# A change to a kernel

A Trainium2 kernel in Tile for eight cores. Each change is traced through the code before it is run; then its result is given, and at the end why.

## The inputs

From the reference program:

~~~python
D_MODEL = 1024
BATCH = 1
SEQ = 1024
DEPTH = 1
HEAD_DIM = 64
ATTN_HEADS = D_MODEL // 2 // HEAD_DIM
RWKV_HEADS = D_MODEL // 2 // HEAD_DIM
ATTN_WIDTH = ATTN_HEADS * HEAD_DIM
RWKV_WIDTH = RWKV_HEADS * HEAD_DIM
ATTN_BRANCHES = ((128, 1), (512, 4), (2048, 16))
DECAY_LORA = 64
AAA_LORA = 64
GATE_LORA = 128
RWKV_PROJ = 3 * RWKV_WIDTH + DECAY_LORA + AAA_LORA + GATE_LORA
IN_PROJ = 3 * ATTN_WIDTH + RWKV_PROJ
D_FF = 4 * D_MODEL
NORM_EPS = 1e-6
GN_EPS = HEAD_DIM * 1e-5
NEG_INF = -1e30
kernel_name = 'hybrid_dilated_attn_rwkv7_encoder'
_first_inputs = setup_float32
~~~

The reference program's inputs, by name, type and shape, before any split over the cores:

~~~text
x: bfloat16 [1, 1024, 1024]
ln1_g: bfloat16 [1, 1024]
w_in: bfloat16 [1, 1024, 3328]
q_norm_g: bfloat16 [1, 64]
k_norm_g: bfloat16 [1, 64]
tshift_prev: bfloat16 [1, 1792]
tshift_next: bfloat16 [1, 1792]
rwkv_w0: bfloat16 [1, 2, 512]
rwkv_w2: bfloat16 [1, 2, 64, 512]
rwkv_a0: bfloat16 [1, 2, 512]
rwkv_a2: bfloat16 [1, 2, 64, 512]
rwkv_g2: bfloat16 [1, 128, 512]
rwkv_k_k: bfloat16 [1, 512]
rwkv_k_a: bfloat16 [1, 512]
rwkv_r_k: bfloat16 [1, 8, 64]
rwkv_gn_w: bfloat16 [1, 512]
rwkv_gn_b: bfloat16 [1, 512]
w_out: bfloat16 [1, 1024, 1024]
ln2_g: bfloat16 [1, 1024]
w_up: bfloat16 [1, 1024, 4096]
w_down: bfloat16 [1, 4096, 1024]
~~~

## The kernel

This version passes the check below. Parts that the changes do not touch are left out, as marked.

~~~python
import numpy as np
import ml_dtypes
import concourse.bass as bass
import concourse.tile as tile
from concourse import mybir
from concourse.kernels.custom_comms.mesh import tile_mesh_allgather_device, tile_mesh_alltoall_device
DT = mybir.dt
BF, F32 = DT.bfloat16, DT.float32
AF = mybir.ActivationFunctionType
ALU = mybir.AluOpType
AX = mybir.AxisListType
GROUPS = [list(range(8))]
ALL = ("core_a", "core_b", "hbm")
DECAY = float(np.exp(-0.5))
W = 144
NEG = -1e30
def input_shard_spec():
    return {
        "rwkv_w0": (None, None, ALL),
        "rwkv_w2": (None, None, None, ALL),
        "rwkv_a0": (None, None, ALL),
        "rwkv_a2": (None, None, None, ALL),
# ... lines 23 to 29 left out
def _bf(a):
    return np.ascontiguousarray(np.asarray(a, np.float32)).astype(ml_dtypes.bfloat16)
def _tables():
    i64 = np.arange(64)
    ident = np.eye(128)
# ... lines 35 to 47 left out
    i2 = np.vstack([np.eye(64), np.eye(64)])
# ... lines 49 to 57 left out
        lo = 0 if h == 0 else 112
# ... lines 59 to 63 left out
    L = np.where(Cn > 0, np.log(np.maximum(Cn, 1)), NEG)
# ... lines 65 to 68 left out
def kernel(tc, ins, outs):
    from contextlib import ExitStack
    nc = tc.nc
    V, S, G, PE = nc.vector, nc.scalar, nc.gpsimd, nc.tensor
# ... lines 73 to 77 left out
    NOSYNC = mybir.DependencyInfo(mybir.DependencyClass.NoSync, mybir.DependencyReason.DATA)
    SYNC = mybir.DependencyInfo(mybir.DependencyClass.Sync, mybir.DependencyReason.DATA)
    def after(m, q, kind=NOSYNC):
        tc.add_manual_dep(m.ins, q.ins.name, kind, reason="order")
        return m
    last_pe = [None]
    def phases(*groups):
        prev = []
        for g in groups:
            dr = None
            if prev:
                dr = PE.drain()
                for q in prev:
                    after(dr, q)
            cur = []
            for th in g:
                m = th()
                last_pe[0] = m
                if dr is not None:
                    after(m, dr)
                cur.append(m)
            prev = cur
    H = (slice(0, 64), slice(64, 128))
    al = slice(0, 128)
    with ExitStack() as st:
# ... lines 103 to 105 left out
        ma = mst.enter_context(tc.sbuf_pool(name="midA", bufs=1))
# ... lines 107 to 109 left out
        def bk(name, shape=(128, 512), dt=F32):
            return pk.tile(list(shape), dt, name=name, tag="bk")
        def pa(tag, name, shape, dt=F32):
            return pk.tile(list(shape), dt, name=name, tag=tag, bufs=1)
        cb = cp.tile([128, cb_np.shape[1]], BF, name="cb")
        nc.scalar.dma_start(out=cb[:, 0:128], in_=cb_d[:, 0:128])
        xv = ins["x"][0].rearrange("(j p) d -> p j d", p=128)
        xt = [ep.tile([128, 1024], BF, name=f"x{j}") for j in range(8)]
        nc.scalar.dma_start(out=xt[0][:], in_=xv[:, 0, :])
        g1 = cp.tile([128, 16], BF, name="g1")
        nc.scalar.dma_start(out=g1[:, 0:8], in_=ins["ln1_g"][0].rearrange("(k p) -> p k", p=128))
        cols = cp.tile([128, 16], BF, name="cols")
        V.memset(cols[:], 0.0)
        tsv = (ins["tshift_prev"][0], ins["tshift_next"][0])
        colL = cp.tile([128, 4], BF, name="colL")
        for i in range(2):
            nc.scalar.dma_start(out=colL[:, 2 * i:2 * i + 2], in_=tsv[i][1536:1792].rearrange("(a p) -> p a", p=128))
        wi = wp.tile([128, 8, 640], BF, name="wi", tag="wi")
# ... lines 128 to 130 left out
        x_sb = cp.tile([128, 1024], BF, name="x_sb")
        nc.sync.dma_start(out=x_sb[:], in_=ins["x"][0][bass.ds(pid * 128, 128)])
        xe = ep.tile([2, 1024], BF, name="xe")
        em = ep.tile([2, 1], BF, name="em")
# ... lines 135 to 137 left out
        def hcol(dst, base):
            return nc.sync.dma_start(out=wi[:, :, dst:dst + 64], in_=wv[:, :, bass.ds(pid * 64 + base, 64)])
# ... lines 140 to 148 left out
        w2a = cp.tile([64, 2, 64], BF, name="w2a")
        w0r = cp.tile([1, 128], BF, name="w0r")
        a2t = cp.tile([128, 2, 64], BF, name="a2t")
# ... lines 152 to 158 left out
        bias = ma.tile([128, 2240], BF, name="bias")
        ident = cb[:, 0:128]
# ... lines 161 to 164 left out
        i2 = cb[:, 960:1024]
        ones = cb[:, 1024:1152]
        eps = cp.tile([128, 4], F32, name="eps")
# ... lines 168 to 170 left out
        colf = cp.tile([128, 16], F32, name="colf")
        c0 = cp.tile([128, 4], F32, name="c0")
        diag = cp.tile([128, 4, 3, 128], BF, name="diag")
        last_sig = [None]
        def act_l(m):
            if last_sig[0] is not None:
                after(m, last_sig[0])
            return m
        def rsqrt(out, in_, tmp, scale, e):
            n = out.shape[0]
            act_l(S.activation(tmp, in_, AF.Ln, bias=eps[0:n, e:e + 1], scale=scale))
            return act_l(S.activation(out, tmp, AF.Exp, scale=-0.5))
# ... lines 183 to 195 left out
        E = mybir.EngineType
        man = ExitStack()
        man.enter_context(tc.manual_schedule(engines={E.PE, E.Activation, E.DVE, E.Pool}))
        NE = "natural_log_exp_and_others"
        g1f = ep.tile([128, 8], F32, name="g1f")
        ss = ep.tile([128, 3, 2], F32, name="ss")
        V.memset(ss[:, 0, :], 1.0)
        hl = ep.tile([128, 2, 2], BF, name="hl")
        mine = ep.tile([128, 258], BF, name="mine")
        lora = ma.tile([128, 8, 258], BF, name="lora", tag="lora")
        junk = ep.tile([128, 1024], BF, name="junk")
        junkE = ep.tile([2, 1024], F32, name="junkE")
        xTo = ep.tile([128, 8, 130], BF, name="xTo")
        xT = wp.tile([128, 8, 1024], BF, name="xT", tag="xT")
        rstdB = ma.tile([128, 1024], F32, name="rstdB")
        tags = ("so", "sx", "pT", "op")
        tp_ = [[bk(f"tp0{i}", (128, 2, 512), BF) for i in range(4)], None]
        def xtr(j):
            if j == 4:
                tp_[1] = [pa(tags[i], f"tp1{i}", (128, 2, 512), BF) for i in range(4)]
            for k in range(8):
                PE.transpose(tp_[j // 4][k // 2][:, k % 2, 128 * (j % 4):128 * (j % 4) + 128], xt[j][:, 128 * k:128 * k + 128], ident)
        def xev(half):
            for k in range(8):
                o = xT[:, k, 512 * half:512 + 512 * half]
                i = tp_[half][k // 2][:, k % 2, :]
                if k % 3 == 2:
                    S.activation(o, i, AF.Copy, scale=g1f[:, k:k + 1])
                else:
                    V.tensor_scalar(out=o, in0=i, scalar1=g1f[:, k:k + 1], scalar2=None, op0=ALU.mult)
# ... lines 226 to 240 left out
        V.tensor_scalar(out=ss[0:2, 2, 1:2], in0=ss[0:2, 2, 1:2], scalar1=em[:], scalar2=None, op0=ALU.mult)
        V.tensor_copy(hl[:, 0, :], ss[:, 2, :])
        V.tensor_tensor(out=hl[:, 1, :], in0=ss[:, 2, :], in1=hl[:, 0, :], op=ALU.subtract)
# ... lines 244 to 256 left out
        rbS = ep.tile([128, 130], F32, name="rbS")
        S.copy(rbS[:], rbo[:])
        uL = ep.tile([128, 2, 130], BF, name="uL")
        V.tensor_tensor(out=uL[:], in0=lps[:], in1=rbS[:].unsqueeze(1).to_broadcast([128, 2, 130]), op=ALU.mult)
# ... lines 261 to 271 left out
        after(nc.sync.dma_start(out=cb[:, 128:], in_=cb_d[:, 128:]), msg, SYNC)
        after(hcol(512, 0), msg, SYNC)
        after(hcol(576, 512), msg, SYNC)
        after(nc.sync.dma_start(out=bias[:], in_=b_d[bass.ds(pid, 1)].rearrange("a p f -> (a p) f")), msg, SYNC)
# ... lines 276 to 278 left out
        g2t = cp.tile([128, 64], BF, name="g2t")
        G.dma_start(out=g2t[:], in_=ins["rwkv_g2"][0])
        gnb = cp.tile([128, 2, 64], BF, name="gnb")
# ... lines 282 to 290 left out
        def proj(c, name, hh, tag=None):
            ps = pa(tag, f"{name}{hh}", (128, 512)) if tag else bk(f"{name}{hh}")
            for k in range(8):
                PE.matmul(ps[:], wi[:, k, c:c + 128], xT[:, k, 512 * hh:512 + 512 * hh], start=(k == 0), stop=(k == 7))
            return ps
        U = {}
        def evac_u(g, ps, hh):
            V.tensor_tensor(out=U[g][:, 1 + 512 * hh:513 + 512 * hh], in0=ps[:], in1=rstdB[:, 512 * hh:512 + 512 * hh], op=ALU.mult)
        def proj_u(g, c, hh, tag=None):
            if hh == 0:
                U[g] = ma.tile([128, 1026], BF, name=f"U{g}")
                V.memset(U[g][:, 0:1], 0.0)
                V.memset(U[g][:, 1025:1026], 0.0)
            return proj(c, f"pj{g}", hh, tag)
# ... lines 305 to 315 left out
        oneka = cp.tile([128, 1], F32, name="oneka")
        V.tensor_scalar(out=oneka[:], in0=colf[:, 10:11], scalar1=-1.0, scalar2=1.0, op0=ALU.mult, op1=ALU.add)
        def shift(g, rows, name, M=128):
            ts = [bk(f"{name}{hh}") for hh in range(2)]
            for hh in range(2):
                for i, o in ((0, 1), (1, 0), (2, 2)):
                    PE.matmul(ts[hh][0:M, :], diag[rows, g, i, 0:M], U[g][rows, o + 512 * hh:o + 512 * hh + 512], start=(i == 0), stop=(i == 2))
            return ts
# ... lines 324 to 327 left out
        sig = ma.tile([128, 8, 128], BF, name="sig", tag="sig")
        af = ma.tile([128, 1024], BF, name="af", tag="af")
# ... lines 330 to 343 left out
        for lp, w in ((li, 0), (le, 1)):
            for q in range(2):
                for b in range(4):
                    for d in range(2):
                        PE.matmul(lp[q][H[d], 128 * b:128 * b + 128], sig[:, 4 * q + b, 64 * d:64 * d + 64], tri[:, d, 128 * w:128 * w + 128], start=True, stop=True)
        k_ps = shift(2, H[1], "k_ps")
        kr = ma.tile([128, 1024], BF, name="kr", tag="kr")
        sq = ma.tile([64, 1024], BF, name="sq", tag="sq")
        ff = ma.tile([128, 1024], BF, name="ff", tag="ff")
        kt = ma.tile([128, 1024], BF, name="kt")
        for q in range(2):
            V.tensor_scalar(out=hv(kr, q), in0=k_ps[q][:], scalar1=colf[:, 9:10], scalar2=None, op0=ALU.mult)
            V.tensor_tensor(out=hv(sq, q), in0=hv(kr, q)[0:64], in1=hv(kr, q)[0:64], op=ALU.mult)
            G.tensor_scalar(out=hv(ff, q), in0=hv(af, q), scalar1=colf[:, 10:11], scalar2=oneka[:], op0=ALU.mult, op1=ALU.add)
        eL = ma.tile([128, 1024], BF, name="eL", tag="eL")
        eN = ma.tile([128, 1024], BF, name="eN", tag="eN")
        eP = ma.tile([128, 1024], BF, name="eP", tag="eP")
        eh = ma.tile([128, 16], F32, name="eh")
        for q in range(2):
            act_l(S.activation(hv(eP, q), le[q][:], AF.Exp, scale=-DECAY))
            act_l(S.activation(hv(eN, q), li[q][:], AF.Exp, scale=DECAY))
        for q in range(2):
            act_l(S.activation(hv(eL, q), li[q][:], AF.Exp, scale=-DECAY))
        for q in range(2):
            lc = li[q][:].rearrange("p (c t) -> p c t", c=8)
            act_l(S.activation(eh[0:64, 8 * q:8 * q + 8], lc[0:64, :, 63], AF.Exp, scale=-DECAY))
            act_l(S.activation(eh[64:128, 8 * q:8 * q + 8], lc[64:128, :, 0], AF.Exp, scale=-DECAY))
        for q in range(2):
            V.tensor_tensor(out=hv(kt, q), in0=k_ps[q][:], in1=hv(ff, q), op=ALU.mult)
        evac_u(3, proj_u(3, 384, 0), 0)
        sk = bk("sk", (128, 8))
        for b in range(8):
            PE.matmul(sk[:, b:b + 1], sq[:, 128 * b:128 * b + 128], ones[0:64, 0:1], start=True, stop=True)
        rnt = ma.tile([128, 8], F32, name="rnt")
        rnc = ma.tile([128, 8], BF, name="rnc")
        rsqrt(rnc[:], sk[:], rnt[:], 1.0, 1)
        pj31 = proj_u(3, 384, 1, "sx")
        rk_ = [bk("rk0", (128, 4, 128)), bk("rk1", (128, 4, 128))]
        for b in range(8):
            PE.matmul(rk_[b // 4][:, b % 4, :], rnc[:, b:b + 1].to_broadcast([128, 128]), ident, start=True, stop=True)
        pq = [proj(512, "pjqk", q, ("so", "op")[q]) for q in range(2)]
        c8 = lambda a: a.rearrange("p (c t) -> p c t", c=8)
        cq = lambda q: slice(8 * q, 8 * q + 8)
        AR = ma.tile([128, 16, 2, 64], BF, name="AR")
        kk = ma.tile([128, 1024], BF, name="kk", tag="bA")
        bb = ma.tile([128, 1024], BF, name="bb", tag="bB")
        be = ma.tile([128, 16, 64], BF, name="be")
        ka = ma.tile([128, 16, 64], BF, name="ka")
        rkt = ma.tile([128, 1024], BF, name="rkt")
        for q in range(2):
            G.tensor_tensor(out=ka[:, cq(q), :], in0=c8(hv(kt, q)), in1=c8(hv(eN, q)), op=ALU.mult)
        for q in range(2):
            V.tensor_tensor(out=hv(kk, q), in0=hv(kr, q), in1=rk_[q][:].rearrange("p a b -> p (a b)"), op=ALU.mult)
            V.tensor_tensor(out=AR[:, cq(q), 0, :], in0=c8(hv(kk, q)), in1=c8(hv(eP, q)), op=ALU.mult)
            V.tensor_tensor(out=hv(bb, q), in0=hv(kk, q), in1=hv(af, q), op=ALU.mult)
            V.tensor_tensor(out=be[:, cq(q), :], in0=c8(hv(bb, q)), in1=c8(hv(eN, q)), op=ALU.mult)
# ... lines 400 to 403 left out
        def prod(name, lhs, rhs, n=64, c0_=0, add=None):
            h = 512 // n
            ts = [bk(f"{name}_{i}", [128, h, n]) for i in range(2)]
            def mm(i, d, c):
                cc = c0_ + i * h + c
                r = []
                ext = add is not None and i == 1
                r.append(lambda: PE.matmul(ts[i][H[d], c, :], lhs(d, cc), rhs(d, cc), start=True, stop=not ext))
                if ext:
                    r.append(lambda: PE.matmul(ts[i][H[d], c, :], ident[H[d], H[d]], add(d, cc), start=False, stop=True))
                return r
            A = [f for c in range(h) for i, d in ((0, 0), (1, 1)) for f in mm(i, d, c)]
            B = [f for c in range(h) for i, d in ((0, 1), (1, 0)) for f in mm(i, d, c)]
            return ts, A, B
        def tprod(name, src):
            ts = [bk(f"{name}_{i}", [128, 8, 64], BF) for i in range(2)]
            def mm(i, d, c):
                return lambda: PE.transpose(ts[i][H[d], c, :], src(d, 8 * i + c), ident[H[d], H[d]])
            return ts, [mm(i, d, c) for c in range(8) for i, d in ((0, 0), (1, 1))], [mm(i, d, c) for c in range(8) for i, d in ((0, 1), (1, 0))]
        def go(*ps):
            phases([f for p in ps for f in p[1]], [f for p in ps for f in p[2]])
            return [p[0] for p in ps]
        def vcopy(dst, ts, h=8):
            V.tensor_copy(dst[:, 0:h, :], ts[0][:])
            S.copy(dst[:, h:2 * h, :], ts[1][:])
        V2 = ma.tile([128, 16, 64], BF, name="V2")
        Ab = mp.tile([128, 16, 128], BF, name="Ab")
        Ak = ma.tile([128, 16, 128], BF, name="Ak", tag="lora")
        RR = mp.tile([128, 16, 2, 64], BF, name="RR")
        bt = ma.tile([128, 16, 64], BF, name="bt", tag="af")
        kT_ = ma.tile([128, 16, 64], BF, name="kT_", tag="eP")
        Bm = ma.tile([128, 16, 64], BF, name="Bm", tag="sig")
        TT = ma.tile([128, 16, 64], BF, name="TT0", tag="eN")
        qraw = ma.tile([128, 1024], F32, name="qraw")
        rS = mp.tile([128, 1024], BF, name="rS")
        gt = mp.tile([128, 8, 64], BF, name="gt")
        e2 = ma.tile([128, 16], F32, name="e2")
        cat = cp.tile([128, 1024], BF, name="cat")
        mA = maskA.unsqueeze(1).to_broadcast([128, 4, 128])
        mAh = lambda u: maskA[:, 64 * u:64 * u + 64].unsqueeze(1).to_broadcast([128, 8, 64])
        mB = maskB.unsqueeze(1).to_broadcast([128, 8, 64])
        ARr = lambda d, c: AR[H[d], c].rearrange("p a t -> p (a t)")
        at_ = lambda d, c: AR[H[d], c, 0, :]
        be_ = lambda d, c: be[H[d], c, :]
        Pn = lambda d, c: Bm[H[d], c, :]
        Pt = lambda d, c: Ab[H[d], c, 0:64]
        def qkevac(q, ps):
            V.tensor_tensor(out=hv(qraw, q), in0=ps[:], in1=rstdB[:, 512 * q:512 + 512 * q], op=ALU.mult)
        wo = wp.tile([128, 8, 1024], BF, name="wo")
        wuA = [wp.tile([128, 8, 512], BF, name=f"wu{q}") for q in range(5)]
        wuv = ins["w_up"][0].rearrange("(k p) n -> p k n", p=128)
        after(nc.sync.dma_start(out=wo[0:64], in_=ins["w_out"][0, 0:512].rearrange("(r p) n -> p r n", p=64)), zm, SYNC)
        after(nc.sync.dma_start(out=wo[64:128], in_=ins["w_out"][0, 512:1024].rearrange("(r p) n -> p r n", p=64)), zm, SYNC)
# ... lines 457 to 459 left out
        qsq = tp.tile([128, 1024], BF, name="qsq")
        qrn = tp.tile([128, 1024], F32, name="qrn")
        qT = tp.tile([64, 4, 256], BF, name="qT")
        kT = tp.tile([64, 4, 256], BF, name="kT")
        vown = tp.tile([128, 8, 64], BF, name="vown")
        voth = tp.tile([72, 8, 2, 64], BF, name="voth")
        qkg = cp.tile([64, 3], F32, name="qkg")
        (abt, bmt) = go(prod("ab", be_, at_), prod("bm", at_, be_))
        qkevac(0, pq[0])
        S.activation(hv(qsq, 0), hv(qraw, 0), AF.Square)
        evac_u(3, pj31, 1)
        qkevac(1, pq[1])
        S.activation(hv(qsq, 1), hv(qraw, 1), AF.Square)
        V.tensor_tensor(out=Ab[:, 0:8, 0:64], in0=abt[0][:], in1=mAh(0), op=ALU.mult)
        V.tensor_tensor(out=Bm[:, 0:8, :], in0=bmt[0][:], in1=mB, op=ALU.mult)
        V.tensor_tensor(out=Ab[:, 8:16, 0:64], in0=abt[1][:], in1=mAh(0), op=ALU.mult)
        V.tensor_tensor(out=Bm[:, 8:16, :], in0=bmt[1][:], in1=mB, op=ALU.mult)
        r_ps = [pa("pT", "r_ps0", (128, 512)), pa("sx", "r_ps1", (128, 512))]
        wb = [r_ps[1]]
        def warm(n):
            for _ in range(n):
                PE.matmul(wb[-1][:, 256:512], ident, cb[:, 320:576], start=True, stop=True)
        warm(6)
        sqk = [pa("so", "sqk0", (128, 512)), pa("op", "sqk1", (128, 512))]
        for q in range(2):
            for i, o in ((0, 1), (1, 0), (2, 2)):
                PE.matmul(r_ps[q][:], diag[H[0], 2, i, :], U[2][H[0], o + 512 * q:o + 512 * q + 512], start=(i == 0), stop=(i == 2))
            S.copy(hv(rS, q), r_ps[q][:])
            G.tensor_tensor(out=AR[:, cq(q), 1, :], in0=c8(hv(rS, q)), in1=c8(hv(eL, q)), op=ALU.mult)
            PE.matmul(sqk[q][:], onesbd, hv(qsq, q), start=True, stop=True)
        for q in range(2):
            G.tensor_tensor(out=hv(rkt, q), in0=hv(rS, q), in1=hv(kt, q), op=ALU.mult)
            rsqrt(hv(qrn, q), sqk[q][:], hv(qrn, q), 1.0 / 64, 0)
        V.tensor_copy(qkg[:, 0:2], cols[0:64, 12:14])
        V.tensor_scalar(out=qkg[:, 2:3], in0=qkg[:, 0:1], scalar1=qkg[:, 1:2], scalar2=0.125, op0=ALU.mult, op1=ALU.mult)
        def qkT(hh):
            pv = lambda a, b: a.rearrange("p (s r) -> p s r", r=4)[b, 128 * hh:128 * hh + 128, :]
            o = lambda t: t[:, :, 128 * hh:128 * hh + 128].rearrange("p r s -> p s r")
            V.tensor_tensor(out=o(kT), in0=pv(qraw, H[1]), in1=pv(qrn, H[1]), op=ALU.mult)
            V.scalar_tensor_tensor(out=o(qT), in0=pv(qraw, H[0]), scalar=qkg[:, 2:3], in1=pv(qrn, H[0]), op0=ALU.mult, op1=ALU.mult)
        t5 = wp.tile([128, 8, 640], BF, name="wu5", tag="wi")
        nc.sync.dma_start(out=t5[:, :, 0:512], in_=wuv[:, :, 2560:3072])
        t67 = wp.tile([128, 8, 1024], BF, name="wu67", tag="xT")
        nc.sync.dma_start(out=t67[:], in_=wuv[:, :, 3072:4096])
        wu.extend([lambda k, q: t5[:, k, 128 * q:128 * q + 128], lambda k, q: t67[:, k, 128 * q:128 * q + 128], lambda k, q: t67[:, k, 512 + 128 * q:640 + 128 * q]])
        def ev_tr(ts, dst):
            V.tensor_copy(dst[:, 0:8, :], ts[0][:])
            S.copy(dst[:, 8:16, :], ts[1][:])
        def p_ak(q):
            return prod(f"ak{q}", lambda d, c: ka[H[d], c, :], ARr, n=128, c0_=8 * q)
        def ev_ak(q, ts):
            for i in range(2):
                o = Ak[:, 8 * q + 4 * i:8 * q + 4 * i + 4, :]
                S.copy(o, ts[i][:])
                G.tensor_tensor(out=o, in0=o, in1=mA, op=ALU.mult)
        vcS = mp.tile([128, 8, 64], BF, name="vcS")
        def v_mm():
            vc = pa("op", "vc", (128, 8, 64))
            for b in range(8):
                for i, o in ((0, 1), (1, 0), (2, 2)):
                    PE.matmul(vc[:, b, :], U[3][0:64, o + 128 * b:o + 128 * b + 128], diag[0:64, 3, i, 0:64], start=(i == 0), stop=(i == 2))
            return vc
        def v_ev(vc):
            S.copy(vcS[:], vc[:])
            for d in range(2):
                for u in range(2):
                    G.tensor_copy(V2[H[d], u:16:2, :], vcS[H[u], :, :])
        gw = {}
        def gate0():
            bon_ps = pa("op", "bon", (128, 8))
            for b in range(8):
                PE.matmul(bon_ps[:, b:b + 1], rkt[:, 128 * b:128 * b + 128], cols[:, 11:12], start=True, stop=True)
            gw["bon"] = mp.tile([128, 8], F32, name="bon")
            V.tensor_copy(gw["bon"][:], bon_ps[:])
        def gate2():
            pre = mp.tile([128, 8, 64], F32, name="pre")
            G.tensor_tensor(out=pre[:], in0=vcS[:], in1=gw["bon"][:].unsqueeze(2).to_broadcast([128, 8, 64]), op=ALU.mult)
            gw[0] = gwg = mp.tile([128, 8, 64], BF, name="gwg")
            G.tensor_tensor(out=gwg[:], in0=gt[:], in1=gnb[:, 0:1, :].to_broadcast([128, 8, 64]), op=ALU.mult)
            gw[1] = preb = mp.tile([128, 8, 64], BF, name="preb")
            G.tensor_tensor(out=preb[:], in0=pre[:], in1=gnb[:, 1:2, :].to_broadcast([128, 8, 64]), op=ALU.add)
            G.tensor_tensor(out=preb[:], in0=preb[:], in1=gt[:], op=ALU.mult)
        b_own = bias[:, 0:512].rearrange("p (h f) -> p h f", h=2)
        b_oth = bias[:, 512:2240].rearrange("p (h d f) -> p h d f", h=2, d=6)
        lsum = tp.tile([128, 8], F32, name="lsum")
        on = tp.tile([128, 8, 64], BF, name="on")
        W_, banks = {}, {}
        others = lambda r: [q for q in range(4) if q != r]
        def scores(i):
            sx = pa("sx", f"sx{i}", [128, 432])
            r, h = divmod(i, 2)
            lo_ = 0 if h == 0 else 112
            so = pa("so", f"so{i}", [128, 512])
            wb.append(so)
            qq = qT[:, r, 128 * h:128 * h + 128]
            PE.matmul(so[:, 0:256], qq, kT[:, r, :], start=True, stop=True)
            for u, q in enumerate(others(r)):
                PE.matmul(sx[:, W * u:W * u + W], qq, kT[:, q, lo_:lo_ + W], start=True, stop=True)
            W_["s", i] = so, sx
        def softmax(i):
            r, h = divmod(i, 2)
            so, sx = W_["s", i]
            sb = t2.tile([128, 688], F32, name=f"sb{i}", tag="sb")
            mx = t2.tile([128, 3], F32, name=f"mx{i}", tag="mx")
            V.tensor_tensor_reduce(out=sb[:, 0:256], in0=so[:, 0:256], in1=b_own[:, h, :], scale=1.0, scalar=-3e38, op0=ALU.add, op1=ALU.max, accum_out=mx[:, 0:1])
            W_["sb", i] = sb, mx
        def softmax2(i):
            r, h = divmod(i, 2)
            so, sx = W_["s", i]
            sb, mx = W_["sb", i]
            V.tensor_tensor_reduce(out=sb[:, 256:688], in0=sx[:, 0:432], in1=b_oth[:, h, 3 - r:6 - r, :].rearrange("p d f -> p (d f)"), scale=1.0, scalar=-3e38, op0=ALU.add, op1=ALU.max, accum_out=mx[:, 1:2])
            V.tensor_scalar(out=mx[:, 2:3], in0=mx[:, 0:1], scalar1=mx[:, 1:2], scalar2=-1.0, op0=ALU.max, op1=ALU.mult)
        def sexp(i):
            sb, mx = W_["sb", i]
            pe_ = t2.tile([128, 688], BF, name=f"pe{i}", tag="pe")
            act_l(S.activation(pe_[:], sb[:], AF.Exp, bias=mx[:, 2:3], accum_out=lsum[:, i:i + 1]))
            W_["pe", i] = pe_
        def ptr(i, u):
            pe_ = W_["pe", i]
            if u == 0:
                W_["pT", i] = pa("pT", f"pT{i}", [128, 8, 128], BF)
                for b in range(2):
                    PE.transpose(W_["pT", i][:, b, :], pe_[:, 128 * b:128 * b + 128], ident)
            for b in ((0, 1), (2, 3, 4, 5))[u]:
                PE.transpose(W_["pT", i][0:72, 2 + b, :], pe_[:, 256 + 72 * b:256 + 72 * b + 72], ident)
        def ptev(i):
            pT = W_["pT", i]
            pts = t2.tile([128, 8, 128], BF, name=f"pts{i}", tag="pts")
            S.copy(pts[:, 0:2, :], pT[:, 0:2, :])
            V.tensor_copy(pts[0:72, 2:8, :], pT[0:72, 2:8, :])
            W_["pts", i] = pts
        def pv_(i):
            r, h = divmod(i, 2)
            pts = W_["pts", i]
            banks[i] = pa("op", f"o{i}", [128, 64])
            op_ = banks[i][:]
            for b in range(2):
                PE.matmul(op_, pts[:, b, :], vown[:, 2 * r + b, :], start=(b == 0), stop=False)
            for b in range(6):
                PE.matmul(op_, pts[0:72, 2 + b, :], voth[:, 2 * others(r)[b // 2] + h, b % 2, :], start=False, stop=(b == 5))
        def onev(i):
            op_ = banks[i][:]
            rl = t2.tile([128, 1], F32, name=f"rl{i}", tag="rl")
            V.reciprocal(rl[:], lsum[:, i:i + 1])
            S.activation(on[:, i, :], op_, AF.Copy, scale=rl[:])
        def o_tr(h):
            oT_ = W_["oT", h] = pa("pT", f"oT{h}", [128, 4, 128], BF)
            for r in range(4):
                PE.transpose(oT_[0:64, r, :], on[:, 2 * r + h, :], ident)
        def o_ev(h):
            V.tensor_copy(cat[0:64, 512 * h:512 * h + 512].rearrange("c (p r) -> c r p", r=4), W_["oT", h][0:64, :, :])
        V.memset(e2[:], 0.0)
        def tt(lev):
            oT, Pk = TT, Pn
            return prod(f"tt{lev}", Pk, lambda d, c: oT[H[d], c, :])
        def ttev(lev, ts):
            t = ma.tile([128, 16, 64], BF, name=f"TT{lev + 1}", tag=("eL", "eN")[lev % 2])
            for u in range(2):
                V.tensor_tensor(out=t[:, 8 * u:8 * u + 8, :], in0=ts[u][:], in1=TT[:, 8 * u:8 * u + 8, :], op=ALU.add)
            return t
        def newP(lev):
            return ma.tile([128, 16, 64], BF, name=f"P{lev}", tag=("bA", "bB")[lev % 2])
        def evPT(lev, ts):
            t = mp.tile([128, 16, 64], BF, name=f"PT{lev}", tag="PT", bufs=2)
            S.copy(t[:, 0:8, :], ts[0][:])
            V.tensor_copy(t[:, 8:16, :], ts[1][:])
            return lambda d, c: t[H[d], c, :]
        of = lambda t: lambda d, c: t[H[d], c, :]
        tsP, tsT = go(prod("p0", Pt, Pn), prod("pt0", Pn, Pt))
        P = newP(0)
        vcopy(P[:], tsP)
        V.tensor_tensor(out=TT[:], in0=i2.unsqueeze(1).to_broadcast([128, 16, 64]), in1=Ab[:, :, 0:64], op=ALU.subtract)
        Pt = evPT(0, tsT)
        Pn = of(P)
        gps_ = pa("sx", "g_ps", (128, 8, 64))
        for b in range(8):
            PE.matmul(gps_[:, b, :], lora[:, b, 128:256], g2t[:], start=True, stop=True)
        S.copy(gt[:], gps_[:])
        vo_ps = pa("pT", "vo", [128, 8, 64], BF)
        vx_ps = pa("so", "vx", [72, 16, 64], BF)
        uv = U[3][64:128, 1:1025].rearrange("p (s r) -> p s r", r=4)
        for r in range(4):
            for h in range(2):
                i = 2 * r + h
                PE.transpose(vo_ps[:, i, :], uv[:, 128 * h:128 * h + 128, r], ident[64:128, 64:128])
                for b in range(2):
                    s0_ = (0 if h == 0 else 112) + 72 * b
                    PE.transpose(vx_ps[:, 2 * i + b, :], uv[:, s0_:s0_ + 72, r], ident[64:128, 64:128])
        S.copy(vown[:], vo_ps[:])
        qkT(0)
        p_bt = lambda: tprod("trbt", be_)
        p_kt = lambda: tprod("trkt", lambda d, c: ka[H[d], c, :])
        second = [lambda: [prod("pt1", Pn, Pt), tprod("trat", at_)], lambda: [prod("pt2", Pn, Pt), p_ak(0)],
                  lambda: [prod("pt3", Pn, Pt), p_ak(1)], lambda: [p_bt(), p_kt()]]
        for lev in range(5):
            i = lev - 1
            nxt = prod(f"p{lev + 1}", Pt, Pn) if lev < 4 else prod("akv", lambda d, c: Ak[H[d], c, 0:64], lambda d, c: V2[H[d], c, :])
            tsTT, tsP = go(tt(lev), nxt)
            if lev > 1:
                ptr(i - 1, 0)
                ptr(i - 1, 1)
            TT = ttev(lev, tsTT)
            if lev == 4:
                S.copy(RR[:, 0:8, 1, :], tsP[0][:])
                S.copy(RR[:, 8:16, 1, :], tsP[1][:])
                ptev(i - 1)
                scores(i)
                warm(3)
                pv_(i - 1)
                softmax(i)
                softmax2(i)
                (tsr,) = go(prod("ar", be_, lambda d, c: AR[H[d], c, 1, :]))
                V.tensor_tensor(out=Ab[:, 0:8, 64:128], in0=tsr[0][:], in1=mAh(1), op=ALU.mult)
                S.copy(Ab[:, 8:16, 64:128], tsr[1][:])
                G.tensor_tensor(out=Ab[:, 8:16, 64:128], in0=Ab[:, 8:16, 64:128], in1=mAh(1), op=ALU.mult)
                onev(i - 1)
                sexp(i)
                scores(4)
                warm(2)
                softmax(4)
                softmax2(4)
                break
            P = newP(lev + 1)
            S.copy(P[:, 0:8, :], tsP[0][:])
            S.copy(P[:, 8:16, :], tsP[1][:])
            tsA, tsB = go(*second[lev]())
            if lev > 1:
                ptev(i - 1)
            if i >= 0:
                scores(i)
            if lev == 0:
                vc = v_mm()
            if lev > 1:
                pv_(i - 1)
            if lev < 3:
                Pt = evPT(lev + 1, tsA)
            Pn = of(P)
            if lev == 0:
                ev_tr(tsB, RR[:, :, 0, :])
                v_ev(vc)
                V.tensor_copy(voth[:].rearrange("p a c b -> p (a c) b"), vx_ps[:])
                qkT(1)
            elif lev < 3:
                ev_ak(lev - 1, tsB)
            else:
                ev_tr(tsA, bt[:])
                ev_tr(tsB, kT_[:])
            if i >= 0:
                softmax(i)
                softmax2(i)
            if lev > 1:
                onev(i - 1)
            if i >= 0:
                sexp(i)
                warm(1)
        V.tensor_tensor(out=e2[0:64, 0:15], in0=eh[0:64, 0:15], in1=eh[0:64, 1:16], op=ALU.mult)
        V.tensor_tensor(out=e2[64:128, 1:16], in0=eh[64:128, 1:16], in1=eh[64:128, 0:15], op=ALU.mult)
        Xn = mp.tile([128, 16, 128], BF, name="Xn")
        tsx = go(*[prod(f"x{q}", lambda d, c: TT[H[d], c, :], lambda d, c: RR[H[d], c].rearrange("p a t -> p (a t)"), n=128, c0_=8 * q) for q in range(2)])
        ptr(3, 0)
        ptr(3, 1)
        for q in range(2):
            V.tensor_scalar_mul(Xn[:, 8 * q:8 * q + 4, :], tsx[q][0][:], -1.0)
            S.activation(Xn[:, 8 * q + 4:8 * q + 8, :], tsx[q][1][:], AF.Copy, scale=-1.0)
        sexp(4)
        ptev(3)
        warm(2)
        MT = ma.tile([128, 16, 64], BF, name="MT", tag="sq")
        (ts,) = go(prod("mt", lambda d, c: Xn[H[d], c, 0:64], lambda d, c: bt[H[d], c, :]))
        for u in range(2):
            V.tensor_tensor(out=MT[:, 8 * u:8 * u + 8, :], in0=ts[u][:], in1=i2.unsqueeze(1).to_broadcast([128, 8, 64]), op=ALU.add)
        pv_(3)
        onev(3)
        gps = [bk(f"gps{i}", [128, 8, 64]) for i in range(2)]
        opened = {}
        def into(key, *a, **kw):
            m = PE.matmul(*a, start=key not in opened, skip_group_check=True, **kw)
            if key in opened:
                after(m, opened[key])
            else:
                opened[key] = m
            return m
        def gmm(i, d, c):
            o = gps[i][H[d], c, :]
            cc = 8 * i + c
            if cc == (15 if d == 0 else 0):
                return []
            stop = cc == (0 if d == 0 else 15)
            return [lambda: into(("g", i, d), o, kT_[H[d], cc, :], V2[H[d], cc, :], stop=False),
                    lambda: into(("g", i, d), o, bt[H[d], cc, :], Xn[H[d], cc, 64:128], stop=stop)]
        phases([f for c in range(8) for i, d in ((0, 0), (1, 1)) for f in gmm(i, d, c)],
               [f for c in range(8) for i, d in ((0, 1), (1, 0)) for f in gmm(i, d, c)])
        Hs = ma.tile([128, 16, 64], BF, name="Hs", tag="ff")
        V.memset(Hs[0:64, 0, :], 0.0)
        V.memset(Hs[64:128, 15, :], 0.0)
        QT = ma.tile([128, 16, 64], BF, name="QT", tag="kr")
        def ymm(u):
            for c in (2 * u, 2 * u + 1):
                o = W_["yp"][64 * (c % 2):64 * (c % 2) + 64, c // 2, :]
                into(("y", c % 2), o, Ak[:, c, 64:128], V2[:, c, :], stop=False)
                into(("y", c % 2), o, Ab[:, c, 64:128], Xn[:, c, 64:128], stop=False)
        from functools import partial as F
        T0, T1, TE = (lambda i: F(ptr, i, 0)), (lambda i: F(ptr, i, 1)), (lambda i: F(ptev, i))
        SC, SA, SB, PV, ON, Y = [(lambda fn: lambda i: F(fn, i))(fn) for fn in (scores, softmax, softmax2, pv_, onev, ymm)]
        def q_mm(u):
            if u == 0:
                W_["q"] = prod("qt", lambda d, c: Xn[H[d], c, 0:64], lambda d, c: Ab[H[d], c, 64:128])
                phases(W_["q"][1])
            else:
                phases([], W_["q"][2])
        def q_ev(u):
            V.tensor_tensor(out=QT[:, 8 * u:8 * u + 8, :], in0=W_["q"][0][u][:], in1=AR[:, 8 * u:8 * u + 8, 1, :], op=ALU.add)
            if u:
                W_["yp"] = bk("yp", [128, 8, 64])
        SE, WM = (lambda i: F(sexp, i)), F(warm, 1)
        steps = [[F(gate0), T0(4), T1(4)], [TE(4), SC(5)], [SA(5), PV(4)], [SB(5), ON(4), SE(5), F(q_mm, 0)], [F(q_mm, 1), WM, F(gate2)],
                 [T0(5), F(q_ev, 0)], [T1(5), TE(5), SC(6)], [SA(6), PV(5), F(q_ev, 1)], [SB(6), ON(5), SE(6), Y(0)], [Y(1), Y(2)],
                 [T0(6), Y(3)], [T1(6), TE(6), SC(7)], [SA(7), PV(6), Y(4)], [SB(7), ON(6), SE(7), Y(5)], [Y(6), Y(7), F(o_tr, 0)]]
        for s in range(0, 15):
            for d in range(2):
                c = s if d == 0 else 15 - s
                n = c + 1 if d == 0 else c - 1
                g = gps[c // 8][H[d], c % 8, :]
                if s:
                    PE.matmul(g, MT[H[d], c, :], Hs[H[d], c, :], start=False, stop=True, skip_group_check=True)
                if d == 0:
                    V.tensor_scalar_mul(Hs[H[d], n, :], g, e2[H[d], c:c + 1])
                else:
                    S.activation(Hs[H[d], n, :], g, AF.Copy, scale=e2[H[d], c:c + 1])
            for f in steps[s]:
                f()
        o_ev(0)
        ptr(7, 0)
        ptr(7, 1)
        ptev(7)
        yp = W_["yp"]
        for s in range(16):
            c = (7 - s // 2) if s % 2 == 0 else (8 + s // 2)
            o = yp[64 * (c % 2):64 * (c % 2) + 64, c // 2, :]
            PE.matmul(o, QT[:, c, :], Hs[:, c, :], start=False, stop=True, skip_group_check=True)
        pv_(7)
        st8 = mp.tile([128, 6, 8], F32, name="st8")
        ysq = mp.tile([128, 8, 64], F32, name="ysq", tag="fB")
        yc = mp.tile([128, 8, 64], BF, name="yc")
        yg = mp.tile([128, 8, 64], BF, name="yg")
        yb = mp.tile([128, 8, 64], BF, name="yb")
        S.activation(ysq[:], yp[:], AF.Square)
        onev(7)
        V.reduce_sum(st8[:, 0, :], yp[:], axis=AX.X)
        V.reduce_sum(st8[:, 3, :], ysq[:], axis=AX.X)
        V.tensor_scalar_mul(st8[:, 1, :], st8[:, 0, :], 1.0 / 64)
        V.tensor_tensor(out=st8[:, 2, :], in0=st8[:, 0, :], in1=st8[:, 1, :], op=ALU.mult)
        V.tensor_tensor(out=st8[:, 3, :], in0=st8[:, 3, :], in1=st8[:, 2, :], op=ALU.subtract)
        V.tensor_scalar_max(st8[:, 3, :], st8[:, 3, :], 0.0)
        rsqrt(st8[:, 5, :], st8[:, 3, :], st8[:, 4, :], 1.0 / 64, 2)
        o_tr(1)
        wb.append(pa("op", "idle", (128, 512)))
        warm(16)
        V.tensor_tensor(out=yc[:], in0=yp[:], in1=st8[:, 1, :].unsqueeze(2).to_broadcast([128, 8, 64]), op=ALU.subtract)
        V.tensor_tensor(out=yg[:], in0=yc[:], in1=gw[0][:], op=ALU.mult)
        o_ev(1)
        yT = [pa(("so", "sx")[u], f"yT{u}", [128, 512], BF) for u in range(2)]
        for u in range(2):
            hs = slice(4 * u, 4 * u + 4)
            V.tensor_tensor(out=yg[:, hs, :], in0=yg[:, hs, :], in1=st8[:, 5, hs].unsqueeze(2).to_broadcast([128, 4, 64]), op=ALU.mult)
            V.tensor_tensor(out=yb[:, hs, :], in0=yg[:, hs, :], in1=gw[1][:, hs, :], op=ALU.add)
            for b in range(4):
                PE.transpose(yT[u][64:128, 128 * b:128 * b + 128], yb[:, 4 * u + b, :], ident)
            (S.copy, V.tensor_copy)[u](cat[64:128, 512 * u:512 * u + 512], yT[u][64:128, :])
        warm(18)
        man.close()
        catr = cp.tile([128, 8, 128], BF, name="catr")
        tile_mesh_alltoall_device(tc, catr[:], cat[:].rearrange("p (s f) -> p s f", s=8), replica_groups=GROUPS)
        mst.close()
        with tc.sbuf_pool(name="mlp", bufs=1) as lp_:
            wd = [lp_.tile([128, 4, 1024], BF, name=f"wd{q}") for q in range(8)]
            wdv = ins["w_down"][0].rearrange("(k p) n -> p k n", p=128)
            x2p = [pa(t, f"x2p{t}", (128, 512)) for t in ("so", "sx")]
            g2f = lp_.tile([128, 8], BF, name="g2f")
            V.tensor_copy(g2f[:], g1[:, 8:16])
            for hh in range(2):
                for r in range(8):
                    om = PE.matmul(x2p[hh][:], catr[:, r, :], wo[:, r, 512 * hh:512 * hh + 512], start=(r == 0), stop=(r == 7))
                    if hh == 0 and r == 0:
                        om0 = om
            for q in range(8):
                after(nc.sync.dma_start(out=wd[q][:], in_=wdv[:, 4 * q:4 * q + 4, :]), om0, SYNC)
            x2b = lp_.tile([128, 1024], BF, name="x2b")
            x2 = lp_.tile([128, 1024], F32, name="x2")
            h2 = lp_.tile([128, 8, 128], BF, name="h2")
            for hh in range(2):
                cs = slice(512 * hh, 512 * hh + 512)
                V.tensor_tensor(out=x2b[:, cs], in0=x2p[hh][:], in1=x_sb[:, cs], op=ALU.add)
                hp = bk(f"h2p{hh}", [128, 4, 128], BF)
                for k in range(4):
                    PE.transpose(hp[:, k, :], x2b[:, 512 * hh + 128 * k:512 * hh + 128 * k + 128], ident)
                V.tensor_tensor(out=h2[:, 4 * hh:4 * hh + 4, :], in0=hp[:], in1=g2f[:, 4 * hh:4 * hh + 4].unsqueeze(2).to_broadcast([128, 4, 128]), op=ALU.mult)
            for hh in range(2):
                cs = slice(512 * hh, 512 * hh + 512)
                V.tensor_tensor(out=x2[:, cs], in0=x2p[hh][:], in1=x_sb[:, cs], op=ALU.add)
            ss2 = lp_.tile([128, 4], F32, name="ss2")
            junk2 = lp_.tile([128, 1024], BF, name="junk2")
            S.activation(junk2[:], x2[:], AF.Square, accum_out=ss2[:, 0:1])
            V.tensor_scalar(out=ss2[:, 1:2], in0=ss2[:, 0:1], scalar1=1.0 / 1024, scalar2=1e-6, op0=ALU.mult, op1=ALU.add)
            V.reciprocal(ss2[:, 2:3], ss2[:, 1:2])
            act = lp_.tile([128, 32, 128], BF, name="act")
            for f in range(8):
# ... lines 867 to 870 left out
                rel = lp_.tile([128, 512], F32, name=f"rel{f}", tag="rel", bufs=2)
# ... lines 872 to 874 left out
            for n, nw in enumerate((256, 256, 256, 256)):
# ... lines 876 to 878 left out
                fin = lp_.tile([128, nw], BF, name=f"fin{n}")
                V.scalar_tensor_tensor(out=fin[:], in0=dn[:], scalar=ss2[:, 2:3], in1=x2[:, o0:o0 + nw], op0=ALU.mult, op1=ALU.add)
                full = lp_.tile([128, 8, nw], BF, name=f"full{n}")
                tile_mesh_allgather_device(tc, full[:], fin[:], "R p f -> S p R f", replica_groups=GROUPS)
# ... lines 883 to 885 left out
~~~

## The check

Each version is built for the chip and then run in the instruction-level simulator with its race detector on. The run must end, and the outputs must be finite and agree with the reference within bounds. A version can fail by a data race, a semaphore race, a deadlock, NaN or inf, wrong values, a read of memory that it has not written, or a refusal by the build. The simulator fills memory that was never written with NaN and refuses most reads of bytes that still belong to an earlier tile. Tile gives a tile its slot at its first write; tiles of one tag take their slots in the order in which the code first writes them, while other ready work may be reordered; a deadlock over slots is found when the kernel is built.

## Change 1, to the kernel above

~~~diff
--- before.py
+++ after.py
@@ -714,6 +714,10 @@
                 warm(1)
         V.tensor_tensor(out=e2[0:64, 0:15], in0=eh[0:64, 0:15], in1=eh[0:64, 1:16], op=ALU.mult)
         V.tensor_tensor(out=e2[64:128, 1:16], in0=eh[64:128, 1:16], in1=eh[64:128, 0:15], op=ALU.mult)
+        e2s = ma.tile([128, 8], F32, name="e2s")
+        V.memset(e2s[:], 0.0)
+        V.tensor_copy(e2s[0:64, :], e2[0:64, 0:16:2])
+        V.tensor_copy(e2s[64:128, 0:7], e2[64:128, 2:16:2])
         Xn = mp.tile([128, 16, 128], BF, name="Xn")
         tsx = go(*[prod(f"x{q}", lambda d, c: TT[H[d], c, :], lambda d, c: RR[H[d], c].rearrange("p a t -> p (a t)"), n=128, c0_=8 * q) for q in range(2)])
         ptr(3, 0)
@@ -725,11 +729,21 @@
         ptev(3)
         warm(2)
         MT = ma.tile([128, 16, 64], BF, name="MT", tag="sq")
-        (ts,) = go(prod("mt", lambda d, c: Xn[H[d], c, 0:64], lambda d, c: bt[H[d], c, :]))
-        for u in range(2):
-            V.tensor_tensor(out=MT[:, 8 * u:8 * u + 8, :], in0=ts[u][:], in1=i2.unsqueeze(1).to_broadcast([128, 8, 64]), op=ALU.add)
-        pv_(3)
-        onev(3)
+        eye = lambda d, c: ident[H[d], H[d]]
+        ts, mtA, mtB = prod("mt", lambda d, c: Xn[H[d], c, 0:64], lambda d, c: bt[H[d], c, :], add=eye)
+        mps = pa("op", "m_ps", (128, 8, 64))
+        def mmm(d, j):
+            o = mps[H[d], j, :]
+            return [lambda: PE.matmul(o, bt[H[d], 2 * j, :], Xn[H[d], 2 * j, 0:64], start=True, stop=False),
+                    lambda: PE.matmul(o, eye(d, 0), eye(d, 0), start=False, stop=True)]
+        phases(mtA + [f for j in range(8) for f in mmm(0, j)], mtB + [f for j in range(8) for f in mmm(1, j)])
+        V.tensor_tensor(out=MT[:, 0:8, :], in0=ts[0][:], in1=i2.unsqueeze(1).to_broadcast([128, 8, 64]), op=ALU.add)
+        S.copy(MT[:, 8:16, :], ts[1][:])
+        pair = [ma.tile([128, 16, 64], BF, name=f"pair{u}", tag=("bB", "bA")[u]) for u in range(2)]
+        Mn, MTs = pair[0][:, 0:8, :], pair[0][:, 8:16, :]
+        Gf, MT2 = pair[1][:, 0:8, :], pair[1][:, 8:16, :]
+        S.copy(Mn, mps[:])
+        V.tensor_tensor(out=MTs, in0=MT[:, 1:16:2, :], in1=e2s[:].unsqueeze(2).to_broadcast([128, 8, 64]), op=ALU.mult)
         gps = [bk(f"gps{i}", [128, 8, 64]) for i in range(2)]
         opened = {}
         def into(key, *a, **kw):
@@ -749,6 +763,23 @@
                     lambda: into(("g", i, d), o, bt[H[d], cc, :], Xn[H[d], cc, 64:128], stop=stop)]
         phases([f for c in range(8) for i, d in ((0, 0), (1, 1)) for f in gmm(i, d, c)],
                [f for c in range(8) for i, d in ((0, 1), (1, 0)) for f in gmm(i, d, c)])
+        ptr(4, 0)
+        ptr(4, 1)
+        S.copy(Gf[:, 0:4, :], gps[0][:, 0:8:2, :])
+        V.tensor_copy(Gf[:, 4:8, :], gps[1][:, 0:8:2, :])
+        m2p = pa("sx", "m2p", (128, 8, 64))
+        def m2mm(d, j):
+            return lambda: PE.matmul(m2p[H[d], j, :], Mn[H[d], j, :], MTs[H[d], (j if d == 0 else j - 1) % 8, :], start=True, stop=True)
+        def g2mm(d, j):
+            c = 2 * j + 1 if d == 0 else 2 * j - 1
+            return c // 8, lambda: PE.matmul(gps[c // 8][H[d], c % 8, :], MTs[H[d], c // 2, :], Gf[H[d], j, :], start=False, stop=True, skip_group_check=True)
+        phases([m2mm(0, j) for j in range(8)], [m2mm(1, j) for j in range(8)])
+        S.copy(MT2[:, 0:4, :], m2p[:, 0:4, :])
+        V.tensor_copy(MT2[:, 4:8, :], m2p[:, 4:8, :])
+        g2 = [(d,) + g2mm(d, j) for x in range(7) for d, j in ((0, x), (1, 7 - x))]
+        phases([f for d, b, f in g2 if d == b], [f for d, b, f in g2 if d != b])
+        pv_(3)
+        onev(3)
         Hs = ma.tile([128, 16, 64], BF, name="Hs", tag="ff")
         V.memset(Hs[0:64, 0, :], 0.0)
         V.memset(Hs[64:128, 15, :], 0.0)
@@ -763,34 +794,66 @@
         SC, SA, SB, PV, ON, Y = [(lambda fn: lambda i: F(fn, i))(fn) for fn in (scores, softmax, softmax2, pv_, onev, ymm)]
         def q_mm(u):
             if u == 0:
-                W_["q"] = prod("qt", lambda d, c: Xn[H[d], c, 0:64], lambda d, c: Ab[H[d], c, 64:128])
+                W_["q"] = prod("qt", lambda d, c: Xn[H[d], c, 0:64], lambda d, c: Ab[H[d], c, 64:128], add=lambda d, c: AR[H[d], c, 1, :])
                 phases(W_["q"][1])
             else:
                 phases([], W_["q"][2])
         def q_ev(u):
-            V.tensor_tensor(out=QT[:, 8 * u:8 * u + 8, :], in0=W_["q"][0][u][:], in1=AR[:, 8 * u:8 * u + 8, 1, :], op=ALU.add)
-            if u:
+            if u == 0:
+                V.tensor_tensor(out=QT[:, 0:8, :], in0=W_["q"][0][0][:], in1=AR[:, 0:8, 1, :], op=ALU.add)
+            else:
+                S.copy(QT[:, 8:16, :], W_["q"][0][1][:])
                 W_["yp"] = bk("yp", [128, 8, 64])
         SE, WM = (lambda i: F(sexp, i)), F(warm, 1)
-        steps = [[F(gate0), T0(4), T1(4)], [TE(4), SC(5)], [SA(5), PV(4)], [SB(5), ON(4), SE(5), F(q_mm, 0)], [F(q_mm, 1), WM, F(gate2)],
-                 [T0(5), F(q_ev, 0)], [T1(5), TE(5), SC(6)], [SA(6), PV(5), F(q_ev, 1)], [SB(6), ON(5), SE(6), Y(0)], [Y(1), Y(2)],
-                 [T0(6), Y(3)], [T1(6), TE(6), SC(7)], [SA(7), PV(6), Y(4)], [SB(7), ON(6), SE(7), Y(5)], [Y(6), Y(7), F(o_tr, 0)]]
-        for s in range(0, 15):
+        steps = [[TE(4), SC(5), F(gate0)], [SA(5), PV(4), F(q_mm, 0)], [SB(5), ON(4), F(q_mm, 1), SE(5), F(gate2)], [SC(6), F(q_ev, 0)],
+                 [T0(5), T1(5), SA(6), F(q_ev, 1)], [SB(6), TE(5), SE(6), Y(0), Y(1), PV(5)], [SC(7), ON(5), Y(2), Y(3), T0(6), T1(6)],
+                 [SA(7), TE(6), Y(4), Y(5), Y(6), Y(7), PV(6)]]
+        def put(eng, d, n, c):
+            g = gps[c // 8][H[d], c % 8, :]
+            if eng is V:
+                V.tensor_scalar_mul(Hs[H[d], n, :], g, e2[H[d], c:c + 1])
+            else:
+                S.activation(Hs[H[d], n, :], g, AF.Copy, scale=e2[H[d], c:c + 1])
+        def grow(d, j):
+            PE.matmul(gps[j // 4][H[d], 2 * j % 8, :], MT[H[d], 2 * j, :], Hs[H[d], 2 * j, :], start=False, stop=True, skip_group_check=True)
+        def spread(d, lo, hi):
+            n = slice(2 * lo + 1, 2 * hi, 2) if d == 0 else slice(2 * lo - 1, 2 * hi - 2, 2)
+            i0 = lo % 4
+            V.tensor_tensor(out=Hs[H[d], n, :], in0=gps[lo // 4][H[d], 2 * i0:2 * (i0 + hi - lo) - 1:2, :],
+                            in1=e2[H[d], 2 * lo:2 * hi - 1:2].unsqueeze(2).to_broadcast([64, hi - lo, 64]), op=ALU.mult)
+        for s in range(8):
             for d in range(2):
-                c = s if d == 0 else 15 - s
-                n = c + 1 if d == 0 else c - 1
-                g = gps[c // 8][H[d], c % 8, :]
+                if s == 7 and d == 0:
+                    continue
+                j = s if d == 0 else 8 - s
+                c = 2 * j + 1 if d == 0 else 2 * j - 1
                 if s:
-                    PE.matmul(g, MT[H[d], c, :], Hs[H[d], c, :], start=False, stop=True, skip_group_check=True)
-                if d == 0:
-                    V.tensor_scalar_mul(Hs[H[d], n, :], g, e2[H[d], c:c + 1])
+                    PE.matmul(gps[c // 8][H[d], c % 8, :], MT2[H[d], j, :], Hs[H[d], 2 * j, :], start=False, stop=True, skip_group_check=True)
+                put((V, S)[d], d, c + 1 if d == 0 else c - 1, c)
+            if 1 <= s <= 7:
+                if s != 4:
+                    grow(0, s)
+                    grow(1, 8 - s)
                 else:
-                    S.activation(Hs[H[d], n, :], g, AF.Copy, scale=e2[H[d], c:c + 1])
+                    grow(0, 4)
+            if s == 5:
+                spread(0, 0, 4)
+                spread(1, 5, 8)
             for f in steps[s]:
                 f()
+            if s == 4:
+                grow(1, 4)
+        spread(0, 4, 8)
+        spread(1, 1, 4)
+        spread(1, 4, 5)
+        ptr_first = [T0(7), T1(7)]
+        SB(7)()
+        SE(7)()
+        ON(6)()
+        o_tr(0)
         o_ev(0)
-        ptr(7, 0)
-        ptr(7, 1)
+        for f in ptr_first:
+            f()
         ptev(7)
         yp = W_["yp"]
         for s in range(16):
~~~

### Trace

1. The diff, hunk by hunk.
 - Hunk 1: new SBUF tile `e2s` [128, 8] F32 in `ma`, a memset and two strided copies from `e2`.
 - Hunk 2: `mt` now takes `add=eye`. New PSUM tile `m_ps` (tag "op"); new `pair0`/`pair1` on tags "bB"/"bA", split into `Mn`, `MTs`, `Gf`, `MT2`. `pv_(3)` and `onev(3)` leave this place.
 - Hunk 3: after the `gmm` phases come `ptr(4, ·)`, two copies from `gps` into `Gf`, `m2p` (tag "sx"), the `MT2` copies and the `g2` matmuls into `gps`. `pv_(3)` and `onev(3)` return here.
 - Hunk 4: `qt` takes an `add` for its second tile, `q_ev` is split, `steps` shrinks from 15 to 8. The chain uses `MT2`, with `put`, `grow` and `spread`. The tail (`SB(7)`, `SE(7)`, `ON(6)`, `o_tr(0)`) moves.

2. `e2s`. Is every column written? `V.memset(e2s[:], 0.0)` covers all, then partitions 0-63 get e2[0,2,..,14] (8 values). Partitions 64-127 columns 0-6 get e2[2,4,..,14] (slice 2:16:2, 7 values). `e2` itself was zeroed by `V.memset(e2[:], 0.0)`, so column 15 of the lower half and column 0 of the upper are defined. All on the Vector engine, with tile dependencies. Closed.

3. `mt` with the identity. For i == 1, `mm` emits a matmul with start=True, stop=False and then an identity matmul with start=False on the same columns. Does another start clear the bits between the two? The PSUM page of the Trainium skill states that a first-flagged matmul clears bits over the bank and the quadrants it writes. List order puts the identity matmul directly after its partner; the next chunk's start comes later, when the earlier sum is finished. `mmm` likewise keeps its two matmuls adjacent, in another bank. Closed.

4. The algebra. For d=0, H[2j+2] = e2[2j+1]·(G[2j+1] + MT[2j+1]ᵀ·e2[2j]·(G[2j] + MT[2j]ᵀ H[2j])). `MTs[j]` = MT[2j+1]·e2[2j], and `Mn` holds the transpose of MT[2j], because its operands are swapped and I is symmetric. `m2mm` gives Mnᵀ·MTs = MT[2j]·MTs, which as a stationary operand yields MTsᵀ·MT[2j]ᵀ. Correct. For d=1 the pair is (2j, 2j-1): `MTs[j-1]` = MT[2j-1]·e2[2j], matching `c // 2` = j-1. j = 0 wraps to index 7 with e2s = 0, finite and unused.

5. Chain trips. s=0: d=0 c=1, n=2; d=1 j=8, c=15, n=14, no matmul. s=1: d=0 c=3 with MT2[1], Hs[2]; d=1 j=7, c=13 with MT2[7], Hs[14], n=12. s=4: d=0 c=9, n=10; d=1 j=4, c=7, n=6. s=7: d=0 skipped; d=1 j=1, c=1, n=0. Odd Hs slots: `spread(0, 0, 4)` fills 1,3,5,7; `spread(0, 4, 8)` fills 9..15. `spread(1, 5, 8)` fills 9,11,13; `spread(1, 1, 4)` fills 1,3,5; `spread(1, 4, 5)` fills 7; slot 15 is memset. Every slot is covered. `grow(1, 4)` runs after s=4, before the last spread. Closed.

6. Tags. "op": tile o2 is read by `onev(i - 1)` at lev 4, then `m_ps`, read by `S.copy(Mn, mps[:])`, then o3, bon in step 0, o4. "sx": sx4 is read by `softmax2(4)` at lev 4, then `m2p`, then sx5. "pT": pT3, evacuated by `ptev(3)`, then pT4, evacuated by `TE(4)`. Does any tile wait for a reader placed after the new writer? Each reader stands earlier in the code, the tail included: pT6, then oT0, then pT7 called after `o_ev(0)`. "bB" held P3 and "bA" held P4, whose last use is lev 4. `bk`: mt 2 plus gps 2, then qt 2 after mt is read, then yp after `q_ev`. No cycle appears.

7. Who writes what the `Gf` copies read? The reads are `S.copy(Gf[:, 0:4, :], gps[0][:, 0:8:2, :])` and `V.tensor_copy(Gf[:, 4:8, :], gps[1][:, 0:8:2, :])`, over all 128 partitions. Chunks 0,2,4,6 come from gps0 and 8,10,12,14 from gps1. The writer is `gmm`, with `if cc == (15 if d == 0 else 0): return []`. For i=1, the skipped block is c=15, d=0: odd, not read. For i=0, the skipped block is cc=0, d=1: `gps[0][64:128, 0, :]`, and slot 0 is in 0:8:2.

8. Does another line write that block before the copy? Only `into` from `gmm` touches gps earlier; its outputs are `gps[i][H[d], c, :]` exactly. The first matmul with start in that half bank clears bits and not data, by the PSUM page of the Trainium skill, and writes no columns of chunk 0. `g2mm` comes after and has odd c. There is no memset of gps. Before the change, d=1 ran c=15..1, so block 0 of the upper half was never read.

9. Does it matter that Gf[64:128, 0] is never consumed? `g2` uses d=1 with j=7..1, so the value itself reaches no output. But the read is still made, by the Scalar engine, on 64 partitions × 64 columns not written under the tile gps0. Its "bk" bank has served many earlier tiles, so those bytes still belong to one of them, and the check refuses such a read. The read is static and occurs on every schedule.

10. Remaining places. The `g2` matmuls accumulate with start=False onto columns written by `gmm`, whose bits are set; `opened` starts each half bank once. `m2p` is written for all j and both d before its copies. `q_ev(1)` copies a tile whose AR term the added matmul supplied. Operands are legal: Scalar and Vector read PSUM, and GpSimd is not given any.

11. Weighing: algebra, tags, order and chain close. The one open finding is certain, the copy of chunk 0 in partitions 64-127 of gps0. The forecast is that the simulator refuses this read of bytes not written under that tile, before outputs are compared.

Verdict before the run: it reads memory that it has not written, or goes out of bounds (chance of passing: 10 in 100).

### Result

The version read memory that it had not written, or went out of bounds.

~~~text
concourse.bass_interp.WorkerFailure: Worker process crashed during simulation: 1 (exit code 1), 2 (exit code 1), 3 (exit code 1), 4 (exit code 1), 5 (exit code 1), 6 (exit code 1), 7 (exit code 1), 8 (exit code 1)
Worker 1 raised RuntimeError: Attempt to read data for psum tensor gps0_1891 (id: 113) accessed memory that's potentially conflicting with
- x0_0_1743 (line 111, id: 105)
(The other workers' errors are in this exception's `raised`, and on stderr.)
~~~

## Trying a fix

Steps 7 to 9 found this fault. The message's `gps0_1891` is the tile that `S.copy(Gf[:, 0:4, :], gps[0][:, 0:8:2, :])` reads, and `x0_0_1743` the earlier "bk" tile whose bytes remain at `gps[0][64:128, 0, :]`. The copy must leave out that block, which `g2mm` never consumes.

~~~diff
--- before.py
+++ after.py
@@ -766,5 +766,6 @@
         ptr(4, 0)
         ptr(4, 1)
-        S.copy(Gf[:, 0:4, :], gps[0][:, 0:8:2, :])
+        S.copy(Gf[0:64, 0:4, :], gps[0][0:64, 0:8:2, :])
+        S.copy(Gf[64:128, 1:4, :], gps[0][64:128, 2:8:2, :])
         V.tensor_copy(Gf[:, 4:8, :], gps[1][:, 0:8:2, :])
         m2p = pa("sx", "m2p", (128, 8, 64))
~~~

The two copies read chunks 0, 2, 4, 6 of the lower half and 2, 4, 6 of the upper, all written by `gmm`. `Gf[64:128, 0]` stays unwritten, and `g2` reads only j = 1 to 7 there. The `gps[1]` copy skips chunk 15 by its stride, and every `spread` reads written chunks. The remaining risk is a second fault hidden behind the refusal, such as reading sums whose last matmul had stop=False, or the shortened chain's order. Chance of passing: 82 in 100.

The patched version passed the check.

The run confirms that no remaining copy or `spread` reads unwritten PSUM and that the shortened chain meets the check; the patched version was not run on a chip. The patch cures the fault: the unused block is no longer read. It costs one more Scalar copy, gives up no part of the change and orders nothing that the single copy did not order. Zeroing `gps[0][64:128, 0, :]` before the copy would be another place, not run.

## Why change 1 failed

The deciding rule is the check's own: most reads of bytes that still belong to an earlier tile are refused, this copy's among them, whether or not the value is used later. Before the change, the d=1 chain read chunks 15 to 1 one at a time, so the block that `gmm` skips was never touched.

On a chip the copied values would land in `Gf[64:128, 0, :]`. `g2` takes d=1 only with j from 7 down to 1, so no matmul reads them. Only the checker objects.

The trace in hindsight. Steps 7 to 9 decided it, and they hold: the skipped block lies in the copy's even chunks, and no later matmul consumes what was copied. Recounted from the code, the `g2` range for d=1 is j=7 to 1, the block is 64 by 64, and the even slots of the `gps[1]` copy miss chunk 15. The pass of the patched version shows that the algebra, the tag order, the chain coverage and the identity matmuls of steps 3 to 6 and 10 meet the check.

To carry over. When a change adds a read of a tile whose writers skip some blocks, list the skipped blocks, here per half of the partitions, and test each against the slice that is read, even where the values are never used.
